# A change to a kernel

A Trainium2 kernel in raw Bass. Each change is traced through the code before it is run; then its result is given, and at the end why.

## The inputs

From the reference program:

~~~python
D_MODEL = 1024
BATCH = 1
SEQ = 512
DEPTH = 1
HEAD_DIM = 64
N_HEADS = D_MODEL // HEAD_DIM
N_HEADS_A = N_HEADS // 2
N_HEADS_B = N_HEADS - N_HEADS_A
DILATED_CONFIGS = ((128, 1), (512, 4), (2048, 16))
BLOCK = 128
KV_RANK = D_MODEL // 8
IDX_HEADS = 8
IDX_DIM = 64
IDX_SCALE = (IDX_HEADS * IDX_DIM) ** -0.5
TOPK_MAX = 256
D_FF = -(-8 * D_MODEL // (3 * 256)) * 256
EPS = 1e-6
SPLITS = (N_HEADS_A * HEAD_DIM, N_HEADS_A * HEAD_DIM, N_HEADS_A * HEAD_DIM,
          N_HEADS_B * HEAD_DIM, KV_RANK,
          IDX_HEADS * IDX_DIM, IDX_DIM, IDX_HEADS)
D_IN = sum(SPLITS)
D_MIX = 2 * D_MODEL
D_CONV = D_MIX // 2
D_LRU = D_MIX - D_CONV
CONV_GROUPS = 8
LRU_HEADS = 8
LRU_HEAD_DIM = D_LRU // LRU_HEADS
CONV_KERNEL = 31
SHORT_CONV = 4
LRU_C = 8.0
D_IN_2 = 3 * D_CONV + 2 * D_LRU
_drawn_inputs = setup_inputs
def setup_inputs(seed=0):
    out = dict(first_inputs(seed))
    for name, value in second_inputs(seed + 1).items():
        if name != "x":
            out[name + "_2"] = value
    return out
def setup_inputs(seed=0):
    import zlib
    import numpy as np
    out = dict(_drawn_inputs(seed))
    spreads = {}
    factors = {'b_ada': 3.321,
     'g_attn': 3.475,
     'kv_norm_g': 8.0,
     'g_ffn': 8.0,
     'dw_b_2': 6.475,
     'cln_g_2': 3.789,
     'cln_b_2': 8.0,
     'pw2_b_2': 7.011,
     'br_2': 46.048,
     'bi_2': 8.0}
    for name, (base, spread) in spreads.items():
        noise = np.random.default_rng([zlib.crc32(name.encode()), seed]).standard_normal(out[name].shape)
        drawn = base * np.exp(spread * noise) if base else spread * noise
        out[name] = __import__('jax').numpy.asarray(drawn.astype(out[name].dtype))
    for name, factor in factors.items():
        out[name] = (out[name] * factor).astype(out[name].dtype)
    return out
~~~

## The kernel

This version passes the check below. Parts that the changes do not touch are left out, as marked.

~~~python
from contextlib import ExitStack
import concourse.bass as bass
from concourse import mybir
F32 = mybir.dt.float32
F32R = mybir.dt.float32r
ALU = mybir.AluOpType
ACT = mybir.ActivationFunctionType
P = 128
T = 512
TT = T // P
D = 1024
KD = D // P
D_FF = 2816
KF = D_FF // P
HD = 64
# ... lines 16 to 19 left out
NCOL = 256
CONV = 31
SHORT = 4
PADV, PADL = CONV - 1, SHORT - 1
# ... lines 24 to 26 left out
N_IN = len(W_IN_COLS)
C_OUT = N_IN
C_GU = C_OUT + 4
C_DOWN = C_GU + 2 * (D_FF // NCOL)
# ... lines 31 to 34 left out
C_END = C_OUT2 + 4
ADA1, ADA2 = 24, 12
ADA_FIRST = 8
ADA_WINDOW = {0: 3, 1: 3, 2: 3, 3: 0, 4: 2, 5: 2}
# ... lines 39 to 49 stand in the diff
ADA_ITEMS = KD + 1
LRU_SLOT = 10
MEAN_AFTER, VAR_AFTER, SPREAD_AFTER = 1, 3, 4
LN_CHUNKS = (3,)
RES_AT = (3, 5, 7)
WARM = 4
TAPS_V, TAPS_LX, TAPS_BEFORE = 31, 16, 26
TAPS_A, TAPS_B = (10, 10, 10, 10), (10, 10, 10, 18)
VECS = [("b_ada", 48), ("mod_b_2", 24), ("g_attn", 8), ("g_ffn", 8), ("g_final", 8), ("norm_g_2", 8),
        ("final_g_2", 8), ("cln_g_2", 8), ("cln_b_2", 8), ("pw2_b_2", 8), ("sc_b_2", 8), ("dw_b_2", 8),
        ("br_2", 8), ("bi_2", 8), ("lam_2", 8), ("sc_w_2", 32), ("pad", 48), ("dw_w_2", 248)]
VROW = {}
_at = 0
for _name, _n in VECS:
# ... lines 64 to 69 stand in the diff
        def fixed(name, shape, dt=F32, at=None):
            n = 4
            for s in shape[1:]:
                n *= s
            if at is None:
                at = offset[0]
                offset[0] += (n + 63) // 64 * 64
                assert offset[0] <= nc.sbuf_usable_end, (name, offset[0])
            return nc.alloc_sbuf_tensor_at(name, shape, dt, offset=at), at
        def sem(name):
            return ctx.enter_context(nc.semaphore(name))
        xT, _ = fixed("xT", [P, KD, T])
        act_hi, at_hi = fixed("act_hi", [P, KD, T], F32R)
        act_lo, at_lo = fixed("act_lo", [P, KD, T], F32R)
        w_stage = [fixed(f"w_stage{b}", [P, KD, NCOL])[0] for b in range(2)]
        w_hi = [fixed(f"w_hi{b}", [P, KD, NCOL], F32R)[0] for b in range(2)]
        w_lo = [fixed(f"w_lo{b}", [P, KD, NCOL], F32R)[0] for b in range(2)]
        tmp = [fixed(f"tmp{b}", [P, T])[0] for b in range(4)]
        rstd, _ = fixed("rstd", [P, T])
        ident, _ = fixed("ident_sb", [P, P])
        ones, _ = fixed("ones", [P, P])
        vcol, _ = fixed("vcol", [P, 512])
        mod, _ = fixed("mod", [P, 72])
        scale1, _ = fixed("scale1", [P, 4, KD])
        c_sb, _ = fixed("c_sb", [P, 2, KD])
        c_act, _ = fixed("c_act", [P, 2, KD])
        eps, _ = fixed("eps", [P, 1])
        lam_t, _ = fixed("lam_t", [P, 8, KD])
# ... lines 98 to 103 stand in the diff
        ckv_ss, _ = fixed("ckv_ss", [P, 3, TT])
        region = offset[0]
        dist, _ = fixed("dist_sb", [P, T])
        maskA, _ = fixed("maskA_sb", [P, T])
        causal, _ = fixed("causal_sb", [P, 2, P])
        ada_bufs = [fixed(f"ada_stage{b}", [P, KD, NCOL])[0] for b in range(2)]
        ada_acc = [fixed(f"ada_acc{b}", [P, 2, NCOL])[0] for b in range(2)]
        qaT, at_qa = fixed("qaT", [P, 4, T])
        kaT, at_ka = fixed("kaT", [P, 4, T])
        va, at_va = fixed("va", [P, TT, T])
        qbT, at_qb = fixed("qbT", [P, 4, T])
        x_nat, _ = fixed("x_nat", [P, TT, D], at=at_qa)
        at_score = offset[0]
        score = [None] + [fixed(f"score{i}", [P, P * (i + 1)])[0] for i in range(1, TT)]
        work = [None] + [fixed(f"work{i}", [P, P * (i + 1)])[0] for i in range(1, TT)]
# ... lines 119 to 127 stand in the diff
        ckv, at_ckv = fixed("ckv", [P, TT, P])
        ckvT, _ = fixed("ckvT", [P, T])
        wuk, _ = fixed("wuk", [P, 4, P])
        wuv, at_wuv = fixed("wuv", [P, NH, HD])
        probsT, at_probsT = map(list, zip(*[fixed(f"probsT{b}", [P, TT, P]) for b in range(2)]))
        ada_acc += [fixed(f"ada_acc{b + 2}", [P, 2, NCOL], at=at_probsT[b])[0] for b in range(2)]
        probsT.append(fixed("probsT2", [P, TT, P], at=at_ki)[0])
        comb, at_comb = zip(*[fixed(f"comb{b}", [P, T]) for b in range(2)])
# ... lines 136 to 141 stand in the diff
        ff_hi, _ = fixed("ff_hi", [P, KF, T], F32R)
        ff_lo, _ = fixed("ff_lo", [P, KF, T], F32R)
        ada2_stage, _ = fixed("ada2_stage", [P, KD, NCOL])
        ada2_acc, _ = fixed("ada2_acc", [P, NCOL])
# ... lines 146 to 150 left out
        cgate, _ = fixed("cgate", [P, KD, T])
        wr, _ = fixed("wr_sb", [P, 8, P])
        wi, _ = fixed("wi2_sb", [P, 8, P])
        decay = [fixed(f"decay{m}", [P, T])[0] for m in range(2)]
        hidden = [fixed("hidden0", [P, T])[0], rstd]
        lru_hi, _ = fixed("lru_hi", [P, KD, T], F32R, at=at_lgate)
        lru_lo, _ = fixed("lru_lo", [P, KD, PADL + 1 + T], F32R, at=at_l)
        ln_hi, _ = fixed("ln_hi", [P, KD, T], F32R, at=at_v)
        ln_lo, _ = fixed("ln_lo", [P, KD, T], F32R, at=at_conv)
        o_nat, _ = fixed("o_nat", [P, TT, D], at=at_v)
        bank = [ctx.enter_context(nc.psum_tensor(f"bank{b}", [P, 512], F32)) for b in range(8)]
        def col(name, j):
            c = VROW[name] + j
            return vcol[:, c:c + 1]
        def modc(j):
            return mod[:, j:j + 1]
        SH1, SC1, GA1, SH2, SC2, GA2, SH3, SC3, GA3 = (KD * j for j in range(9))
        s_c = sem("c_loaded")
# ... lines 169 to 175 stand in the diff
        s_hi = sem("w_hi_ready")
# ... lines 177 to 183 stand in the diff
        s_adamm = sem("ada_acc_used")
        s_mod = sem("mod_ready")
        s_set = sem("dve_set")
        s_cact = sem("c_act_ready")
        s_vt = sem("vectors_turned")
# ... lines 189 to 194 stand in the diff
        s_gsqused = sem("gained_squares_added")
        s_col = sem("column_sums_ready")
        s_mq = sem("second_mean_square_ready")
        s_diag = sem("diagonal_ready")
        s_diag1 = sem("second_diagonal_ready")
        s_spread = sem("rstd_spread")
# ... lines 201 to 203 left out
        s_sd = sem("deviation_ready")
        s_u = sem("scaled_ready")
        s_ahi = sem("act_hi_ready")
        s_alo = sem("act_lo_ready")
        s_acc = sem("in_acc_ready")
# ... lines 209 to 277 left out
        s_lam = sem("lam_step")
        s_lama = sem("lam_act")
        s_ot = sem("out_turned")
# ... lines 281 to 286 stand in the diff
            engine.wait_ge(s_ada[ADA_BUF[c]], 16 * ada_use(c))
        def w_cols(w, k0, kn, c0):
            return w.rearrange("(k p) c -> p k c", p=P)[:, k0:k0 + kn, bass.ds(c0, NCOL)]
        @block.sync
        def _(sp):
            def w_dma(n, src, half=None):
                b = n % 2 if half is None else half[0]
                if half is None:
                    if n >= 2:
                        sp.wait_ge(s_lo, n - 1)
                else:
                    sp.wait_ge(s_lo, n - 1)
                kn, cn = src.shape[1], src.shape[2]
                sp.dma_start(w_stage[b][:, 0:kn, 0:cn], src).then_inc(s_stage[b], 16)
            def ada_dma(c):
                if ada_use(c) > 1:
                    last = max(o for o in range(c) if ADA_BUF[o] == ADA_BUF[c])
                    if last in ADA_PE:
                        sp.wait_ge(s_adadir, ADA_PE.index(last) + 1)
                    else:
                        sp.wait_ge(s_adaacc, ADA_ORD[last] + 1)
                elif ADA_BUF[c] == 3:
                    sp.wait_ge(s_xt, KD)
                w, j = (a["w_ada"], c) if c < ADA1 else (a["mod_w_2"], c - ADA1)
                src = w.rearrange("(p t) c -> p t c", t=KD)[:, :, j * NCOL:(j + 1) * NCOL]
# ... lines 312 to 345 stand in the diff
            sp.dma_start(maskA[:], a["maskA"]).then_inc(s_const, 16)
            sp.dma_start(causal[:], a["causal"]).then_inc(s_const, 16)
            sp.dma_start(kvg[:], a["kv_norm_g"].to_broadcast([P, P])).then_inc(s_const, 16)
            ada_dma(ADA_FIRST + 2)
            ada_dma(ADA_FIRST + 3)
            c = ADA_FIRST + 4
            w_in_dma(2)
            w_in_dma(3)
            for n in range(N_IN - 4):
                if n < len(ADA_WINDOW) - 1:
                    end = ADA_FIRST + sum(ADA_WINDOW[m] for m in range(n + 2))
                    for c in range(c, end):
                        ada_dma(c)
# ... lines 359 to 364 stand in the diff
            w_dma(C_OUT, w_cols(a["w_out"], 0, KD, 0))
            w_dma(C_OUT + 1, w_cols(a["w_out"], 0, KD, NCOL))
            for c in range(ADA_ATT, ADA_LOOP):
                ada_dma(c)
            w_dma(C_OUT + 2, w_cols(a["w_out"], 0, KD, 2 * NCOL))
            w_dma(C_OUT + 3, w_cols(a["w_out"], 0, KD, 3 * NCOL))
            def stream(n0, steps, srcs, first=0):
                per = len(srcs)
                with sp.Fori(first, first + steps) as j:
                    for q, src in enumerate(srcs):
                        w_dma(j * per + (n0 + q - first * per), src(j), half=((n0 + q) % 2,))
            sp.wait_ge(s_res, 1)
            with sp.Fori(2, KF // 2 + 2) as j:
                w_dma(j * 2 + (C_GU - 4), w_cols(a["w_gu"], 0, KD, j * NCOL - 2 * NCOL), half=(C_GU % 2,))
                w_dma(j * 2 + (C_GU - 3), w_cols(a["w_gu"], 0, KD, j * NCOL + (D_FF - 2 * NCOL)), half=((C_GU + 1) % 2,))
                sp.wait_ge(s_adaacc, j + (ADA_DVE - 2))
                sp.dma_start(ada2_stage[:], a["mod_w_2"].rearrange("(p t) c -> p t c", t=KD)[
                    :, :, bass.ds(j * NCOL + (ADA_LOOP - ADA1 - 2) * NCOL, NCOL)]).then_inc(s_adaloop, 16)
# ... lines 383 to 398 left out
            for s in range(2 * TT):
                half, t = divmod(s, TT)
                cols = slice(half * D // 2, (half + 1) * D // 2)
                sp.wait_ge(s_on, s + 1)
                sp.dma_start(out[t * P:(t + 1) * P, cols], o_nat[:, t, cols]).then_inc(s_out, 16)
            sp.wait_ge(s_out, 16 * 2 * TT)
        @block.gpsimd
        def _(pool):
            def lo(n, b):
                pool.wait_ge(s_hi, n + 1)
                nc.gpsimd.tensor_tensor(w_lo[b][:], w_stage[b][:], w_hi[b][:].bitcast(F32),
                                        ALU.subtract).then_inc(s_lo, 1)
            slopes = [2.0 ** (-8.0 * (g + 1.0) / 16) for g in range(16)]
            def make_table(g):
# ... lines 413 to 418 left out
                m = nc.gpsimd.tensor_scalar(table[g % 2][:], dist[:], float(slopes[2 * h + kind]), 0.0, ALU.mult, ALU.add)
                if kind == 0:
                    m.then_inc(s_tabm, 1)
# ... lines 422 to 428 stand in the diff
                    make_table(0)
                    make_table(1)
            for g in range(2, NH):
                make_table(g)
            for h in range(NH):
                make_table(NH + h)
                pool.wait_ge(s_tab, NH + h + 1)
                for i in range(TT):
# ... lines 437 to 442 left out
                    if i == 0:
                        nc.gpsimd.tensor_tensor(comb[s % 2][:, 0:n], t, causal[:, 0, :], ALU.add).then_inc(s_comb, 1)
                    else:
                        nc.gpsimd.tensor_tensor(comb[s % 2][:, 0:n], t, work[i][:], ALU.add).then_inc(s_comb, 1)
# ... lines 447 to 456 left out
            for p in range(KD // 2):
# ... lines 458 to 463 left out
                for k in (2 * p, 2 * p + 1):
                    pool.wait_ge(s_lhi, k + 1)
                    nc.gpsimd.tensor_tensor(lru_lo[:, k, 0:T], hidden[k % 2][:], lru_hi[:, k, :].bitcast(F32),
                                            ALU.subtract).then_inc(s_llo, 1)
# ... lines 468 to 471 left out
        def _(pe):
            def chunk_ready(n):
                pe.wait_ge(s_lo, n + 1)
            def normed_parts(j, k):
                pe.wait_ge(s_alo, KD * j + k + 1)
            def tile(dst, b, cols, n_k, rhs_hi, rhs_lo, first=True, last=True, wait=None):
                for k in range(n_k):
                    if wait:
                        wait(k)
                    wh, wl = w_hi[b][:, k, cols], w_lo[b][:, k, cols]
                    pe.matmul(dst, wh, rhs_hi(k), start=(first and k == 0), stop=False)
# ... lines 483 to 490 stand in the diff
                        pe.matmul(dst, wh, act_hi[:, k, :], start=(k == 0), stop=False)
                        pe.matmul(dst, wh, act_lo[:, k, :], start=False, stop=False)
                        mm = pe.matmul(dst, wl, act_hi[:, k, :], start=False, stop=(k == KD - 1))
                        if k == KD - 1:
                            mm.then_inc(ready, 1)
            def tile_tokens(dst, b, cols, t, wait=None):
                ts = slice(t * P, (t + 1) * P)
                for k in range(KD):
# ... lines 499 to 503 left out
                    mm = pe.matmul(dst, al, w_hi[b][:, k, cols], start=False, stop=(k == KD - 1))
                return mm
            norms = [0]
            def column_sums(more=None):
                norms[0] += 1
                pe.wait_ge(s_sqused, (KD - 1) * norms[0])
                if more is not None:
                    pe.wait_ge(s_gsqused, KD - 1)
                for g, src in enumerate((rstd, more) if more is not None else (rstd,)):
                    for t in range(TT):
# ... lines 514 to 532 stand in the diff
                for m in range(2):
# ... lines 534 to 571 stand in the diff
            def acc_bank():
                if t_acc[0] >= 4:
                    pe.wait_ge(s_free, t_acc[0] - 3 + (t_acc[0] - 4 >= 5))
                b = bank[t_acc[0] % 4]
                t_acc[0] += 1
                return b
            pairs = list(enumerate(PAIRS))
# ... lines 579 to 592 left out
            ada_at = [ADA_FIRST]
            def ada_next(count):
                for _ in range(count):
                    ada_products(ada_at[0])
                    ada_at[0] += 1
            for n in range(N_IN):
                chunk_ready(n)
# ... lines 600 to 610 stand in the diff
                        dst = acc_bank()
                        for t in (2 * tp, 2 * tp + 1):
                            mm = tile_tokens(dst[:, (t % 2) * NCOL:(t % 2 + 1) * NCOL], b, slice(0, NCOL), t)
                        mm.then_inc((s_acc, s_wused)[tp], 1)
                else:
                    for m in range(2):
                        tile(acc_bank()[:], b, slice(m * P, (m + 1) * P), KD, hi, lo).then_inc((s_acc, s_wused)[m], 1)
                        ada_next(ADA_AFTER.get(t_acc[0] - 1, 0))
                        if (n, m) == (2, 0):
                            pe.wait_ge(s_free, 4)
                            for t in range(TT):
                                mm = pe.transpose(bank[6][:, t * P:(t + 1) * P], ckvT[:, t * P:(t + 1) * P], ident[:])
                            mm.then_inc(s_ckvt, 1)
                        if (n, m) == (3, 0):
                            pe.wait_ge(s_free, 7)
                            for t in range(TT):
                                mm = pe.transpose(bank[5][:, t * 8:(t + 1) * 8], wiT[HD:HD + 8, t * P:(t + 1) * P],
                                                  ident[HD:HD + 8, HD:HD + 8])
                            mm.then_inc(s_wiT, 1)
                        if n >= 3:
                            logits()
                        if (n, m) == (5, 1):
                            pe.wait_ge(s_ckv, CKV_STEPS)
                            for t in range(TT):
                                mm = pe.transpose(bank[6][:, t * P:(t + 1) * P], ckv[:, t, :], ident[:])
# ... lines 636 to 641 left out
            O_BANK, T_BANK = (7, 1), (6, 0)
# ... lines 643 to 660 left out
            def turn(s):
# ... lines 662 to 665 left out
                for kb in range(i + 1):
                    mm = pe.transpose(bank[T_BANK[s % 2]][:, kb * P:(kb + 1) * P], probs[s % 4][:, kb * P:(kb + 1) * P], ident[:])
                mm.then_inc(s_t, 1)
            def weigh(s):
# ... lines 670 to 679 left out
                for kb in range(i + 1):
                    if kind == "A":
                        half = slice(HD * (h % 2), HD * (h % 2) + HD)
                        lhs, dst = va[:, kb, h * HD:(h + 1) * HD], o[half, qs]
                    else:
                        lhs, dst = ckv[:, kb, :], o[:, qs]
                    mm = pe.matmul(dst, lhs, probsT[s % 3][:, kb, :], start=(kb == 0), stop=(kb == i))
# ... lines 687 to 695 left out
            def first_out(k):
# ... lines 697 to 699 left out
                b, cols = C_OUT % 2, slice(0, P)
# ... lines 701 to 745 left out
            RES = [0]
# ... lines 747 to 848 left out
            with pe.Fori(0, 2) as j:
                for q in range(2):
                    b = (C_PW2 + q) % 2
                    pe.wait_ge(s_lo, j * 2 + (C_PW2 + q + 1))
                    for m in range(2):
                        pe.wait_ge(s_res, 3 * KD - 3 + 2 * q + m)
                        pe.wait_ge(s_yc, j * 4 + (2 * q + m + 1))
                        tile(bank[2 * q + m][:], b, slice(m * P, (m + 1) * P), KD,
                             lambda k: ln_hi[:, k, :], lambda k: ln_lo[:, k, :],
                             wait=(lambda k: pe.wait_ge(s_lnlo, k + 1)) if (q, m) == (0, 0) else None).then_inc((s_pacc, s_wused)[m], 1)
# ... lines 859 to 865 left out
            for s in range(2 * TT):
# ... lines 867 to 871 left out
                for q in range(4):
                    k = 4 * half + q
                    mm = pe.transpose(bank[s % 4][:, q * P:(q + 1) * P], xT[:, k, t * P:(t + 1) * P], ident[:])
                mm.then_inc(s_ot, 1)
        @block.scalar
        def _(act):
            def hi_part(n, b, half):
                act.wait_ge(s_stage[b], half * 16 + 16)
                if not isinstance(n, int) or n >= 2:
                    act.wait_ge(s_wused, n - 1)
# ... lines 882 to 893 stand in the diff
                j = norms[0]
                nc.scalar.activation(nothing[:, 4:5], eps[:, 0:1], ACT.Sqrt)
                for k in range(KD):
                    ready(k)
                    if k >= 3:
                        act.wait_ge(s_sqused, (KD - 1) * (j - 1) + k - 2)
                    nc.scalar.activation((tmp[k % 2] if k else rstd)[:], (src or xT)[:, k, :], ACT.Square).then_inc(s_sq, 1)
                    if gains:
                        if k >= 2:
                            act.wait_ge(s_gsqused, k - 1)
                        nc.scalar.activation(tmp[3 if k else 2][:], xT[:, k, :], ACT.Square, scale=col(gains, k)).then_inc(s_gsq, 1)
                if between:
                    between()
                act.wait_ge(s_col, j)
                nc.scalar.activation(cols[:, 0, :], bank[4][:, 0:TT], ACT.Sqrt, bias=eps[:, 0:1], scale=1.0 / D).then_inc(s_sd, 1)
                if gains:
                    act.wait_ge(s_mq, 1)
                    nc.scalar.activation(cols[:, 4, :], cols[:, 3, :], ACT.Sqrt, bias=eps[:, 0:1], scale=1.0 / D).then_inc(s_sd, 1)
            splits = [0]
            def act_hi_parts(shift):
                j = splits[0]
                splits[0] += 1
# ... lines 916 to 926 stand in the diff
                if last:
                    act.wait_ge(s_wused, n + 1)
                else:
                    firsts[0] += 1
                    act.wait_ge(s_acc, firsts[0])
            def take(n, last, dst, src, scale=1.0):
                t = tiles[0]
                arrived(n, last)
                i = nc.scalar.activation(dst, src(bank[t % 4]), ACT.Copy, scale=scale)
# ... lines 936 to 998 left out
            O_BANK, T_BANK = (7, 1), (6, 0)
            n_items = len(ITEMS)
            def exponentials(s):
# ... lines 1002 to 1005 left out
                nc.scalar.activation(probs[s % 4][:, 0:n], tmp[s % 2][:, 0:n], ACT.Exp, bias=negmax[:, s:s + 1],
                                     scale=-1.0, accum_out=expsum[:, s:s + 1]).then_inc(s_exp, 1)
# ... lines 1008 to 1114 left out
            for slot in range(KD, C_LRU - C_IN2):
                n = C_IN2 + slot
                dst, func, lead = ((l_pad, ACT.Copy, PADL), (lgate, ACT.Silu, 0), (cgate, ACT.Silu, 0))[(slot - KD) // 4]
# ... lines 1118 to 1141 left out
            squares(lambda k: act.wait_ge(s_cen, k + 1), conv, between=chunks_to_var)
            for k in range(KD):
# ... lines 1144 to 1148 left out
                nc.scalar.activation(tmp[2 + k % 2][:], tmp[k % 2][:], ACT.Silu, bias=col("cln_b_2", k)).then_inc(s_lns, 1)
# ... lines 1150 to 1155 left out
            squares(last_tile)
            for s in range(2 * TT):
                half, t = divmod(s, TT)
                act.wait_ge(s_ot, s + 1)
                nc.scalar.activation(o_nat[:, t, half * 512:(half + 1) * 512], bank[s % 4][:], ACT.Copy).then_inc(s_on, 1)
        @block.vector
        def _(dve):
# ... lines 1163 to 1169 stand in the diff
                acc = ada_acc[ADA_ACC[o]]
                if t == KD:
                    dve.wait_ge(s_adastep, steps[0])
                    V.tensor_tensor(acc[:, 0, :], acc[:, 0, :], acc[:, 1, :], ALU.add).then_inc(s_adaacc, 1)
                    return
                if t == 0:
                    ada_wait(dve, c)
                    last = [q for q in range(o) if ADA_ACC[q] == ADA_ACC[o]]
                    if last:
                        dve.wait_ge(s_adamm, last[-1] + 1)
                src, w = ada_stage[c][:, t, :], c_act[:, 0 if c < ADA1 else 1, t:t + 1]
                dst = acc[:, t % 2, :]
# ... lines 1182 to 1188 left out
            def ada(c):
                for t in range(KD + 1):
                    ada_step(c, t)
            dve.wait_ge(s_cact, 1)
            norms = [0]
            def add_squares(k, gained=False):
                j = norms[0] + 1
                if k == 0:
                    return
                dve.wait_ge(s_sq, KD * (j - 1) + k + 1)
                if k >= 2:
                    dve.wait_ge(s_sqused, (KD - 1) * (j - 1) + k - 1)
                V.tensor_tensor(rstd[:], rstd[:], tmp[k % 2][:], ALU.add).then_inc(s_sqused, 1)
                if gained:
                    dve.wait_ge(s_gsq, k + 1)
                    if k >= 2:
                        dve.wait_ge(s_gsqused, k - 1)
                    V.tensor_tensor(tmp[2][:], tmp[2][:], tmp[3][:], ALU.add).then_inc(s_gsqused, 1)
            sds, links = [0], [0]
            def link(i):
                links[0] += 1
                i.then_inc(s_colstep, 1)
                dve.wait_ge(s_colstep, links[0])
            def diagonal(dst, c, ready):
                for t in range(TT):
                    V.tensor_scalar(dst[:, t * P:(t + 1) * P], ident[:], cols[:, c, t:t + 1], None, ALU.mult).then_inc(ready, 1)
            def rstd_columns():
                norms[0] += 1
                sds[0] += 1
                dve.wait_ge(s_sd, sds[0])
                link(V.reciprocal(cols[:, 1, :], cols[:, 0, :]))
                diagonal(rstd, 1, s_diag)
            def rstd_columns_2():
                norms[0] += 1
                dve.wait_ge(s_sd, sds[0] + 1)
                link(V.reciprocal(cols[:, 1, :], cols[:, 0, :]))
                link(V.tensor_tensor(cols[:, 2, :], cols[:, 1, :], cols[:, 1, :], ALU.mult))
                V.tensor_tensor(cols[:, 3, :], cols[:, 2, :], bank[4][:, TT:2 * TT], ALU.mult).then_inc(s_mq, 1)
                diagonal(tmp[2], 1, s_diag1)
                sds[0] += 2
                dve.wait_ge(s_sd, sds[0])
# ... lines 1230 to 1232 left out
            splits = [0]
            def normed(slot, shift, rstd):
                j = splits[0]
                splits[0] += 1
                for k in range(KD + 1):
                    if k < KD:
                        if k >= 2:
                            dve.wait_ge(s_alo, KD * j + k - 1)
                        V.scalar_tensor_tensor(tmp[k % 2][:], xT[:, k, :], scale1[:, slot, k:k + 1], rstd[:],
                                               ALU.mult, ALU.mult).then_inc(s_u, 1)
                    if k >= 1:
# ... lines 1244 to 1270 stand in the diff
                    if not pairs:
                        return
                    s, (i, h) = pairs.pop(0)
# ... lines 1274 to 1278 left out
                    else:
                        dve.wait_ge(s_score, s)
                        V.scalar_tensor_tensor(score[i][:], relu[s % 2][:, 0:n], w, score[i][:], ALU.mult, ALU.add).then_inc(s_score, 1)
            c = ADA_FIRST
            for n in range(6):
# ... lines 1284 to 1286 left out
                if n == 3:
                    dve.wait_ge(s_ckvn, 1)
                    for t in range(TT):
                        V.tensor_tensor_reduce(tmp[2][:, t * P:(t + 1) * P], ckv[:, t, :], ckv[:, t, :], 1.0, 0.0,
                                               ALU.mult, ALU.add, ckv_ss[:, 0, t:t + 1]).then_inc(s_ckv, 1)
# ... lines 1292 to 1330 left out
            O_BANK, T_BANK = (7, 1), (6, 0)
# ... lines 1332 to 1578 left out
VROWS = (128, 80, 128, 120)
# ... lines 1580 to 1621 left out
~~~

## The check

Each version is built for the chip and then run in the instruction-level simulator with its race detector on. The run must end, and the outputs must be finite and agree with the reference within bounds. A version can fail by a data race, a semaphore race, a deadlock, NaN or inf, wrong values, a read of memory that it has not written, or a refusal by the build. The simulator fills memory that was never written with NaN and refuses most reads of bytes that still belong to an earlier tile. The race detector takes semaphore waits and drains, with what follows from them, as order. Queue order serves between TensorE's matmuls and transposes, except in the row-tile case below; on another engine it does not order a compute instruction's write after an earlier compute instruction's read, whatever the distance. It also counts as data races, when nothing orders them, two engines on one PSUM bank and 32-partition quadrant, reads included; two matmuls from different row tiles of one tiling mode into one bank and quadrant; and two Pool instructions in which different Q7 cores both read or both write the same 16 partitions, the cores being counted from each operand's start partition. A wait on an engine's compute instruction covers its earlier compute instructions. Most reads of SBUF or PSUM bytes last written under another tensor's name are refused, padding included.

## Change 1, to the kernel above

~~~diff
--- before.py
+++ after.py
@@ -39,11 +39,12 @@
 ADA_AFTER = {2: 0, 3: 1, 4: 2, 5: 1, 6: 2, 7: 1, 8: 2, 9: 1, 10: 1, 11: 1, 12: 1}
 ADA_ATT = ADA_FIRST + sum(ADA_WINDOW.values())
 ADA_LOOP = ADA_ATT + 4
-ADA_BUF = [0, 1, 2, 4, 5, 6, 7, 8] + [n % 4 for n in range(ADA_ATT - ADA_FIRST)] + [0, 1, 0, 1]
+ADA_PAIRS = ((0, 4), (1, 5), (2, 6), (3, 7))
+ADA_PE = [c for pair in ADA_PAIRS for c in pair]
+ADA_BUF = [0, 2, 5, 7, 1, 4, 6, 8] + [n % 4 for n in range(ADA_ATT - ADA_FIRST)] + [0, 1, 0, 1]
 ITEMS = [(kind, h, i) for kind in "AB" for h in range(NH) for i in range(TT)]
 PAIRS = [(i, h) for i in range(1, TT) for h in range(NH)]
 PAIRS_PER_TILE = 4
-ADA_PE = list(range(0, ADA_FIRST, 2))
 ADA_ORD = {c: n for n, c in enumerate(c for c in range(ADA1 + ADA2) if c not in ADA_PE)}
 ADA_DVE = ADA_ORD[ADA_LOOP]
 ADA_ACC = [o % 4 if o < ADA_ORD[ADA_ATT] else o % 2 for o in range(ADA_DVE)]
@@ -64,6 +65,7 @@
     VROW[_name] = _at
     _at += _n
 NVEC_DMAS = len(VECS) - 1 + 1
+SETS = 8
 def build(nc, a, out):
     with ExitStack() as ctx:
         offset = [nc.sbuf_base + (-nc.sbuf_base) % 64]
@@ -98,6 +100,7 @@
         wi_sb, _ = fixed("wi_sb", [P, TT, 8])
         negmax, at_negmax = fixed("negmax", [P, 64])
         cols, _ = fixed("norm_columns", [P, 8, TT], at=at_negmax)
+        fourths, _ = fixed("fourths", [P, 1], at=at_negmax + 192)
         expsum, _ = fixed("expsum", [P, 64])
         expinv, at_expinv = fixed("expinv", [P, 64])
         nothing, _ = fixed("nothing", [P, 8], at=at_expinv)
@@ -119,9 +122,6 @@
         probs = tmp[2:4] + [fixed(f"probs{b}", [P, T], at=at_score + 2048 * b)[0] for b in range(2)]
         top8 = [None] + [fixed(f"top8_{i}", [P, 8])[0] for i in range(1, TT)]
         qiT, at_qi = fixed("qiT", [P, 4, T])
-        for b, at in enumerate((at_va, at_ka, at_qb, at_qi, at_hi, at_hi + 4 * KD * NCOL, at_lo), start=2):
-            ada_bufs.append(fixed(f"ada_stage{b}", [P, KD, NCOL], at=at)[0])
-        ada_stage = [ada_bufs[b] for b in ADA_BUF]
         qlatT = [fixed(f"qlatT{b}", [P, T], at=at_qi + 2048 * b)[0] for b in range(2)]
         olat = [fixed(f"olat{b}", [P, T], at=at_qi + 2048 * (2 + b))[0] for b in range(2)]
         kiT, at_ki = fixed("kiT", [P, T])
@@ -136,6 +136,11 @@
         relu = [fixed(f"relu{b}", [P, T], at=at_comb[b])[0] for b in range(2)]
         table = [fixed(f"table{b}", [P, T])[0] for b in range(2)]
         kvg, _ = fixed("kvg", [P, P])
+        for b, at in enumerate((at_va, at_ka, at_qb, at_qi, at_score, at_ki, at_probsT[0]), start=2):
+            ada_bufs.append(fixed(f"ada_stage{b}", [P, KD, NCOL], at=at)[0])
+        ada_stage = [ada_bufs[b] for b in ADA_BUF]
+        x_sq, _ = fixed("x_squared", [P, TT, D], at=at_lo)
+        ada_row = [ada_acc[o % 2][:, o // 2 % 2, :] for o in range(4)]
         wiT, _ = fixed("wiT", [P, T], at=at_comb[0])
         vrow, _ = fixed("vrow", [P, 4, P], at=at_wuv)
         offset[0] = region
@@ -169,7 +174,7 @@
         s_ident = sem("ident_loaded")
         s_const = sem("constants_loaded")
         s_vec = sem("vector_rows_loaded")
-        s_x = sem("x_loaded")
+        s_x = [sem(f"x_loaded{t}") for t in range(TT)]
         s_late = sem("head_weights_loaded")
         s_lruw = sem("lru_weights_loaded")
         s_stage = [sem(f"w_stage_loaded{b}") for b in range(2)]
@@ -177,7 +182,10 @@
         s_lo = sem("w_lo_ready")
         s_wused = sem("w_used")
         s_ada = [sem(f"ada_loaded{b}") for b in range(9)]
-        s_adadir = sem("ada_chunk_by_pe")
+        s_adadir = sem("ada_rows_summed")
+        s_rowsb = sem("ada_rows_copied")
+        s_rowmm = sem("ada_rows_turned")
+        s_mod1 = sem("first_mod_ready")
         s_adaloop = sem("ada_loop_loaded")
         s_adastep = sem("ada_step")
         s_adaacc = sem("ada_acc_ready")
@@ -189,6 +197,8 @@
         s_vcol = sem("vcol_ready")
         s_xt = sem("x_turned")
         s_xTr = sem("xT_ready")
+        s_xTo = sem("xT_odd_ready")
+        s_xsq = sem("x_squared")
         s_sq = sem("squares_ready")
         s_sqused = sem("squares_used")
         s_gsq = sem("gained_squares_ready")
@@ -281,6 +291,20 @@
         s_on = sem("out_copied")
         s_out = sem("out_stored")
         block = ctx.enter_context(nc.Block())
+        def vec_parts():
+            parts = []
+            for name, n in VECS:
+                if name == "pad":
+                    continue
+                src = a[name].rearrange("(r c) -> r c", c=P)
+                r0, done = VROW[name], 0
+                while done < n:
+                    tile, row = divmod(r0 + done, P)
+                    m = min(n - done, P - row)
+                    parts.append((vrow[row:row + m, tile, :], src[done:done + m, :]))
+                    done += m
+            assert len(parts) == NVEC_DMAS
+            return parts
         def ada_use(c):
             return ADA_BUF[:c + 1].count(ADA_BUF[c])
         def ada_wait(engine, c):
@@ -312,34 +336,19 @@
                 sp.dma_start(ada_stage[c][:], src).then_inc(s_ada[ADA_BUF[c]], 16)
             sp.dma_start(c_sb[:, 0, :], a["c"].rearrange("o (p t) -> (o p) t", t=KD)).then_inc(s_c, 16)
             sp.dma_start(c_sb[:, 1, :], a["c_2"].rearrange("o (p t) -> (o p) t", t=KD)).then_inc(s_c, 16)
-            for c in range(3):
-                ada_dma(c)
             sp.dma_start(ident[:], a["ident"]).then_inc(s_ident, 16)
             for t in range(TT):
-                sp.dma_start(x_nat[:, t, :], a["x"][t * P:(t + 1) * P, :]).then_inc(s_x, 16)
-            nvec = 0
-            for name, n in VECS:
-                if name == "pad":
-                    continue
-                src = a[name].rearrange("(r c) -> r c", c=P)
-                r0, done = VROW[name], 0
-                while done < n:
-                    tile, row = divmod(r0 + done, P)
-                    m = min(n - done, P - row)
-                    sp.dma_start(vrow[row:row + m, tile, :], src[done:done + m, :]).then_inc(s_vec, 16)
-                    nvec += 1
-                    done += m
-            assert nvec == NVEC_DMAS, nvec
-            for c in range(3, ADA_FIRST - 2):
-                ada_dma(c)
+                sp.dma_start(x_nat[:, t, :], a["x"][t * P:(t + 1) * P, :]).then_inc(s_x[t], 16)
             def w_in_dma(n):
                 c0 = W_IN_COLS[n]
                 cn = min(NCOL, a["w_in"].shape[1] - c0)
                 w_dma(n, a["w_in"].rearrange("(k p) c -> p k c", p=P)[:, :, c0:c0 + cn])
             w_in_dma(0)
-            ada_dma(ADA_FIRST - 2)
-            ada_dma(ADA_FIRST - 1)
+            ada_dma(ADA_PE[0])
+            ada_dma(ADA_PE[1])
             w_in_dma(1)
+            for c in ADA_PE[2:]:
+                ada_dma(c)
             ada_dma(ADA_FIRST)
             ada_dma(ADA_FIRST + 1)
             sp.dma_start(dist[:], a["dist"]).then_inc(s_const, 16)
@@ -359,6 +368,7 @@
                     c = end
                 if n == 3:
                     sp.wait_ge(s_vt, 1)
+                    sp.wait_ge(s_adadir, ADA_FIRST)
                     sp.dma_start(wuk[:], a["w_uk"].rearrange("(g e) d r -> (e d) g r", e=2)).then_inc(s_late, 16)
                     sp.dma_start(wuv[:], a["w_uv"].rearrange("h r d -> r h d")).then_inc(s_late, 16)
                 w_in_dma(n + 4)
@@ -422,7 +432,7 @@
                     pool.wait_ge(s_tabm, h + 1)
                     m = nc.gpsimd.tensor_tensor(table[g % 2][:], table[g % 2][:], maskA[:], ALU.add)
                 m.then_inc(s_tab, 1)
-            for n in range(C_OUT + 2):
+            for n in range(2, C_OUT + 2):
                 lo(n, n % 2)
                 if n == 5:
                     pool.wait_ge(s_const, 16 * NCONST)
@@ -483,8 +493,8 @@
                     pe.matmul(dst, wh, rhs_lo(k), start=False, stop=False)
                     mm = pe.matmul(dst, wl, rhs_hi(k), start=False, stop=(last and k == n_k - 1))
                 return mm
-            def abreast(tiles, j):
-                for k in range(KD):
+            def abreast(tiles, j, ks=range(KD)):
+                for k in ks:
                     normed_parts(j, k)
                     for dst, b, cols, ready in tiles:
                         wh, wl = w_hi[b][:, k, cols], w_lo[b][:, k, cols]
@@ -514,19 +524,17 @@
                         mm = pe.matmul(bank[4][:, g * TT + t:g * TT + t + 1], src[:, t * P:(t + 1) * P], ones[:, 0:1],
                                        start=True, stop=True)
                 mm.then_inc(s_col, 1)
-                if norms[0] > 1:
-                    keep_warm(WARM // 2)
+                keep_warm(WARM // 2)
             def keep_warm(count):
                 for _ in range(count):
                     pe.matmul(bank[6][:, 0:P], ones[:], ones[:], start=True, stop=True)
             def spread(more=None):
-                pe.wait_ge(s_diag, TT * norms[0])
+                pe.wait_ge(s_diag, TT * (norms[0] + 1))
                 mm = pe.matmul(bank[4][:], ones[:], rstd[:], start=True, stop=True).then_inc(s_spread, 1)
                 if more is not None:
                     pe.wait_ge(s_diag1, TT)
                     pe.matmul(bank[5][:], ones[:], more[:], start=True, stop=True).then_inc(s_spread1, 1)
-                if norms[0] > 1:
-                    keep_warm(WARM)
+                keep_warm(WARM)
             def ada_products(c, bank=bank[7]):
                 o = ADA_ORD[c]
                 pe.wait_ge(s_adaacc, o + 1)
@@ -534,38 +542,47 @@
                     mm = pe.matmul(bank[:, 2 * c + m:2 * c + m + 1],
                                    ada_acc[ADA_ACC[o]][:, 0, m * P:(m + 1) * P], ones[:, 0:1], start=True, stop=True)
                 mm.then_inc(s_adamm, 1)
-            def ada_direct(c):
+            def ada_rows(o):
+                c = ADA_PE[o]
                 ada_wait(pe, c)
-                pe.wait_ge(s_cact, 1)
+                if o >= 2:
+                    pe.wait_ge(s_rowsb, o - 1)
+                for t in range(KD):
+                    r = 32 * (t % 4)
+                    mm = pe.matmul(bank[5 + o % 2][r:r + 1, 0:NCOL], c_act[:, 0, t:t + 1], ada_stage[c][:, t, :],
+                                   start=(t < 4), stop=(t >= 4))
+                mm.then_inc(s_adadir, 1)
+            def ada_turn(o):
+                pe.wait_ge(s_rowsb, o + 1)
                 for m in range(2):
-                    for t in range(KD):
-                        mm = pe.matmul(bank[7][:, 2 * c + m:2 * c + m + 1], ada_stage[c][:, t, m * P:(m + 1) * P],
-                                       c_act[:, 0, t:t + 1], start=(t == 0), stop=(t == KD - 1))
-                mm.then_inc(s_adadir, 1)
-            ada_direct(0)
-            ada_direct(2)
-            pe.wait_ge(s_set, 2)
+                    c = 2 * ADA_PE[o] + m
+                    mm = pe.matmul(bank[7][:, c:c + 1], ada_row[o % 4][:, m * P:(m + 1) * P], fourths[:],
+                                   start=True, stop=True)
+                mm.then_inc(s_rowmm, 1)
+            def ada_pair(j):
+                ada_rows(2 * j)
+                ada_rows(2 * j + 1)
+                ada_turn(2 * j)
+                ada_turn(2 * j + 1)
+            pe.wait_ge(s_set, SETS)
             pe.wait_ge(s_ident, 16)
-            pe.wait_ge(s_vec, 16 * NVEC_DMAS)
-            for q, rows in enumerate(VROWS):
-                mm = pe.transpose(bank[4][:, q * P:q * P + rows], vrow[0:rows, q, :], ident[0:rows, 0:rows])
-            mm.then_inc(s_vt, 1)
-            pe.wait_ge(s_x, 16 * TT)
+            for t in range(TT):
+                pe.wait_ge(s_x[t], 16)
             for k in range(KD):
                 if k >= 4:
-                    pe.wait_ge(s_xTr, k - 3)
+                    pe.wait_ge(s_xTr if k % 2 == 0 else s_xTo, (k - 4) // 2 + 1)
                 for t in range(TT):
                     mm = pe.transpose(bank[k % 4][:, t * P:(t + 1) * P], x_nat[:, t, k * P:(k + 1) * P], ident[:])
                 mm.then_inc(s_xt, 1)
-            ada_products(1)
-            ada_direct(4)
-            ada_products(3)
-            ada_direct(6)
-            pe.wait_ge(s_vcol, 2)
-            column_sums()
-            ada_products(5)
-            ada_products(7)
-            spread()
+            pe.wait_ge(s_diag, TT)
+            pe.matmul(bank[4][:], ones[:], rstd[:], start=True, stop=True).then_inc(s_spread, 1)
+            pe.wait_ge(s_vec, 16 * NVEC_DMAS)
+            for q, rows in enumerate(VROWS):
+                mm = pe.transpose(bank[6][:, q * P:q * P + rows], vrow[0:rows, q, :], ident[0:rows, 0:rows])
+            mm.then_inc(s_vt, 1)
+            pe.wait_ge(s_vcol, 3)
+            pe.wait_ge(s_cact, 1)
+            ada_pair(0)
             hi = lambda k: act_hi[:, k, :]
             lo = lambda k: act_lo[:, k, :]
             t_acc = [0]
@@ -600,11 +617,14 @@
                 b = n % 2
                 if n == 0:
                     chunk_ready(1)
-                    dst = [acc_bank()[:] for _ in range(3)]
-                    abreast([(dst[0], 0, slice(0, P), s_acc), (dst[1], 0, slice(P, 2 * P), s_wused),
-                             (dst[2], 1, slice(P, 2 * P), s_acc)], 0)
+                    dst = [acc_bank()[:] for _ in range(4)]
+                    for j in range(len(ADA_PAIRS)):
+                        if j + 1 < len(ADA_PAIRS):
+                            ada_pair(j + 1)
+                        abreast([(dst[0], 0, slice(0, P), s_acc), (dst[1], 0, slice(P, 2 * P), s_wused),
+                                 (dst[2], 1, slice(P, 2 * P), s_acc), (dst[3], 1, slice(0, P), s_wused)], 0, (2 * j, 2 * j + 1))
                 elif n == 1:
-                    tile(acc_bank()[:], b, slice(0, P), KD, hi, lo).then_inc(s_wused, 1)
+                    ada_next(ADA_AFTER[2])
                     ada_next(ADA_AFTER[3])
                 elif n >= 9:
                     for tp in range(2):
@@ -882,12 +902,20 @@
                 nc.scalar.activation(w_hi[b][:], w_stage[b][:], ACT.Copy).then_inc(s_hi, 1)
             act.wait_ge(s_c, 32)
             nc.scalar.activation(c_act[:], c_sb[:], ACT.Silu).then_inc(s_cact, 1)
-            act.wait_ge(s_vt, 1)
-            nc.scalar.activation(vcol[:, 0:208], bank[4][:, 0:208], ACT.Copy).then_inc(s_vcol, 1)
-            nc.scalar.activation(vcol[:, 256:504], bank[4][:, 256:504], ACT.Copy).then_inc(s_vcol, 1)
-            for k in range(KD):
+            for n, (dst, src) in enumerate(vec_parts()):
+                nc.scalar.dma_start(dst, src).then_inc(s_vec, 16)
+            act.wait_ge(s_set, SETS)
+            for t in range(TT):
+                act.wait_ge(s_x[t], 16)
+                nc.scalar.activation(x_sq[:, t, :], x_nat[:, t, :], ACT.Square, accum_out=cols[:, 7, t:t + 1]).then_inc(s_xsq, 1)
+            act.wait_ge(s_xsq, TT)
+            nc.scalar.activation(cols[:, 0, :], cols[:, 7, :], ACT.Sqrt, bias=eps[:, 0:1], scale=1.0 / D).then_inc(s_sd, 1)
+            for k in range(0, KD, 2):
                 act.wait_ge(s_xt, k + 1)
                 nc.scalar.activation(xT[:, k, :], bank[k % 4][:], ACT.Copy).then_inc(s_xTr, 1)
+            act.wait_ge(s_vt, 1)
+            nc.scalar.activation(vcol[:, 0:208], bank[6][:, 0:208], ACT.Copy).then_inc(s_vcol, 1)
+            nc.scalar.activation(vcol[:, 256:504], bank[6][:, 256:504], ACT.Copy).then_inc(s_vcol, 1)
             norms = [0]
             def squares(ready, src=None, gains=None, between=None):
                 norms[0] += 1
@@ -916,11 +944,19 @@
                 for k in range(KD):
                     act.wait_ge(s_u, KD * j + k + 1)
                     nc.scalar.activation(act_hi[:, k, :], tmp[k % 2][:], ACT.Identity, bias=modc(shift + k)).then_inc(s_ahi, 1)
-            act.wait_ge(s_set, 2)
-            squares(lambda k: act.wait_ge(s_xTr, k + 1), between=lambda: hi_part(0, 0, 0))
+            hi_part(0, 0, 0)
             hi_part(1, 1, 0)
-            act.wait_ge(s_mod, 2)
-            act_hi_parts(SH1)
+            splits[0] += 1
+            for j in range(len(ADA_PAIRS)):
+                for o in (2 * j, 2 * j + 1):
+                    act.wait_ge(s_adadir, o + 1)
+                    if o >= 4:
+                        act.wait_ge(s_rowmm, o - 3)
+                    nc.scalar.activation(ada_row[o % 4], bank[5 + o % 2][:, 0:NCOL], ACT.Copy).then_inc(s_rowsb, 1)
+                act.wait_ge(s_mod1, 2 * j + 2)
+                for k in (2 * j, 2 * j + 1):
+                    act.wait_ge(s_u, k + 1)
+                    nc.scalar.activation(act_hi[:, k, :], tmp[k % 2][:], ACT.Identity, bias=modc(SH1 + k)).then_inc(s_ahi, 1)
             tiles = [0]
             firsts = [0]
             def arrived(n, last):
@@ -1163,7 +1199,13 @@
             V = nc.vector
             dve.memset(eps[:], EPS).then_inc(s_set, 1)
             dve.memset(ones[:], 1.0).then_inc(s_set, 1)
-            dve.wait_ge(s_set, 2)
+            dve.memset(fourths[:], 0.0).then_inc(s_set, 1)
+            dve.wait_ge(s_set, 3)
+            for r in range(0, P, 32):
+                dve.memset(fourths[r:r + 1, :], 1.0).then_inc(s_set, 1)
+            dve.memset(bank[5][:, 0:NCOL], 0.0).then_inc(s_set, 1)
+            assert SETS == 8
+            dve.wait_ge(s_set, SETS)
             steps = [0]
             def ada_step(c, t):
                 o = ADA_ORD[c]
@@ -1244,27 +1286,48 @@
                         dve.wait_ge(s_ahi, KD * j + k)
                         V.scalar_tensor_tensor(act_lo[:, k - 1, :], tmp[(k - 1) % 2][:], modc(shift + k - 1),
                                                act_hi[:, k - 1, :].bitcast(F32), ALU.add, ALU.subtract).then_inc(s_alo, 1)
-            ada(1)
-            ada(3)
-            for k in range(KD):
-                add_squares(k)
-            ada(5)
-            ada(7)
-            rstd_columns()
+            sds[0] += 1
+            dve.wait_ge(s_sd, sds[0])
+            link(V.reciprocal(cols[:, 1, :], cols[:, 0, :]))
+            dve.wait_ge(s_ident, 16)
+            diagonal(rstd, 1, s_diag)
+            for k in range(1, KD, 2):
+                dve.wait_ge(s_xt, k + 1)
+                V.tensor_copy(xT[:, k, :], bank[k % 4][:]).then_inc(s_xTo, 1)
+            for n in range(2):
+                dve.wait_ge(s_hi, n + 1)
+                V.tensor_tensor(w_lo[n][:], w_stage[n][:], w_hi[n][:].bitcast(F32), ALU.subtract).then_inc(s_lo, 1)
             dve.wait_ge(s_vcol, 2)
-            dve.wait_ge(s_adadir, len(ADA_PE))
-            dve.wait_ge(s_adamm, ADA_FIRST - len(ADA_PE))
+            V.memset(bank[6][:, 0:NCOL], 0.0).then_inc(s_vcol, 1)
             nm = [0]
             def fold(gain, sc, slot):
                 nm[0] += 1
                 V.scalar_tensor_tensor(scale1[:, slot, :], mod[:, sc:sc + KD], 1.0,
                                        vcol[:, VROW[gain]:VROW[gain] + KD], ALU.add, ALU.mult).then_inc(s_mod, 1)
-            V.tensor_tensor(mod[:, 0:16], bank[7][:, 0:16], vcol[:, 0:16], ALU.add).then_inc(s_mod, 1)
-            dve.wait_ge(s_mod, 1)
-            fold("g_attn", SC1, 0)
-            dve.wait_ge(s_mod, 2)
+            halves = lambda t, j: t[:, 0:2 * KD].rearrange("p (s k) -> p s k", s=2)[:, :, 2 * j:2 * j + 2]
             dve.wait_ge(s_spread, 1)
-            normed(0, SH1, bank[4])
+            dve.wait_ge(s_xTr, KD // 2)
+            dve.wait_ge(s_xTo, KD // 2)
+            splits[0] += 1
+            for j in range(len(ADA_PAIRS)):
+                ks = slice(2 * j, 2 * j + 2)
+                dve.wait_ge(s_rowmm, 2 * j + 2)
+                V.tensor_tensor(halves(mod, j), halves(bank[7], j), halves(vcol, j), ALU.add).then_inc(s_mod1, 1)
+                dve.wait_ge(s_mod1, 2 * j + 1)
+                V.scalar_tensor_tensor(scale1[:, 0, ks], mod[:, SC1 + 2 * j:SC1 + 2 * j + 2], 1.0,
+                                       vcol[:, VROW["g_attn"] + 2 * j:VROW["g_attn"] + 2 * j + 2], ALU.add, ALU.mult).then_inc(s_mod1, 1)
+                dve.wait_ge(s_mod1, 2 * j + 2)
+                for k in (2 * j, 2 * j + 1):
+                    if k >= 2:
+                        dve.wait_ge(s_alo, k - 1)
+                    V.scalar_tensor_tensor(tmp[k % 2][:], xT[:, k, :], scale1[:, 0, k:k + 1], bank[4][:],
+                                           ALU.mult, ALU.mult).then_inc(s_u, 1)
+                for k in (2 * j, 2 * j + 1):
+                    dve.wait_ge(s_ahi, k + 1)
+                    V.scalar_tensor_tensor(act_lo[:, k, :], tmp[k % 2][:], modc(SH1 + k),
+                                           act_hi[:, k, :].bitcast(F32), ALU.add, ALU.subtract).then_inc(s_alo, 1)
+            nm[0] += 1
+            V.memset(nothing[:, 5:6], 0.0).then_inc(s_mod, 2)
             pairs = list(enumerate(PAIRS))
             def scores_sum(count):
                 for _ in range(count):
~~~

### Trace

1. The hunks in order.
 - Constants: `ADA_PAIRS`, `ADA_PE = [0,4,1,5,2,6,3,7]`, `ADA_BUF[0:8] = [0,2,5,7,1,4,6,8]`, `SETS = 8`.
 - SBUF: `fourths` at `at_negmax + 192`; staging buffers 6 to 8 re-placed; `x_sq` on `at_lo`; `ada_row` as views of `ada_acc[0:2]`.
 - Semaphores: `s_x` becomes four; `s_rowsb`, `s_rowmm`, `s_mod1`, `s_xTo`, `s_xsq` are new.
 - `vec_parts`; SP order; vector rows loaded from the scalar queue; SP waits `s_adadir` 8 before `wuk`.
 - Pool `lo` starts at 2. PE: `abreast` in parts, `keep_warm` unconditional, `spread` count, `ada_rows`/`ada_turn`, start order, four tiles in `n == 0`.
 - ACT: squares of `x_nat`, even `xT`, row copies. DVE: memsets, odd `xT`, `w_lo` 0 and 1, paired normalisation, a memset with `s_mod` 2.

2. Placement. A stage is 8·256·4 = 8192 bytes. `va`, `kaT`, `qbT` and `qiT` are 8192 each. At `at_score` stand 4608 + 4608 = 9216. At `at_ki` stand `kiT`, `ckv`, `ckvT`, `wuk`, 2048 each, so the stage ends where `wuv`/`vrow` begins. At `at_probsT[0]` stand two `probsT` and two `comb`, 8192. The only first-use clash is buffer 3 with the second half of `x_nat`. It is first used by c = 11, behind `sp.wait_ge(s_xt, KD)`. Does that also cover the new ACT read of `x_nat`? PE's k = 4 transpose waits `s_xTr` 1, whose ACT copy stands after `act.wait_ge(s_xsq, TT)`. So it does.

3. Reuse of the overlaid bytes. `wuk` is loaded after `s_adadir` 8. `vrow` is read before `s_vt`, which SP awaits before `wuv`. ACT has waited `s_adadir` 8 and DVE `s_rowmm` 8 before either goes on to the projections, so their later writes into `kiT`, `qiT`, `score`, `ada_acc[2]` follow every PE stage read. `x_sq` is written by ACT before `s_sd`, and DVE writes `act_lo` after `s_sd`. `fourths` lies at bytes 192 to 196, past `cols` (128 bytes); `negmax` column 48 reuses it only after the turns.

4. Stage reloads. c = 8 (buffer 0): last is 0, index 0, wait 1. c = 9 (buffer 1): last is 4, index 1, wait 2. c = 10 (buffer 2): last is 1, index 2, wait 3. `ada_rows(o)` increments `s_adadir` in the order of `ADA_PE`, so these fit. `ADA_ORD[8]` is now 0 and `ADA_ACC[0]` is buffer 0 with no `last`; could `ada(8)` overwrite an `ada_row` still in use? DVE has by then waited `s_rowmm` 8. Closed.

5. Set-up counts. The memsets are eps, ones, `fourths` (3), four ones, bank 5: 8 = `SETS`. The rewrite of `fourths` waits 3. Parts: 17 names plus one split of `dw_w_2` at row 384 give 18 = `NVEC_DMAS`. `s_vec` now comes from the scalar queue alone and is awaited in full.

6. Start. ACT squares each row tile with `accum_out=cols[:, 7, t:t+1]`, waits for its own `s_xsq`, then takes the root. DVE waits `s_sd` 1, links the reciprocal, waits `s_ident` and forms the diagonal. Transposes: k = 4 waits `s_xTr` 1, k = 5 `s_xTo` 1, k = 7 `s_xTo` 2; each is the previous reader of the same bank. ACT reads banks 0 and 2, DVE 1 and 3. PE waits `s_diag` only after the transposes, while DVE needs nothing from PE to supply it, so no cycle forms.

7. Unwritten PSUM? `ada_row` copies all 128 partitions of `bank[5 + o % 2][:, 0:NCOL]` though the products write only partitions 0, 32, 64, 96. Bank 5 is zeroed before `s_set` 8. Bank 6 holds vector transposes; ACT copies them (`s_vcol` 2), DVE zeroes 0:256 (`s_vcol` 3), and PE waits 3 before `ada_pair(0)`. The rest stays zero, since the Trainium skill's PSUM page says inactive partitions of a written quadrant keep their data.

8. Row products. t = 0 to 3 start in quadrants 0 to 3, t = 4 to 7 add. Does one start clear another group? The zero region is bank by quadrant on that page, so four groups in four quadrants are independent. All use K = 128, thus one row tile and column tiles 0/32/64/96, which the TensorE page of the Trainium skill allows. `fourths` is one exactly on those rows, so `ada_turn` sums the four partials. Columns 2c, 2c+1 for the pair (j, j+4) are 2j, 2j+1, 8+2j, 9+2j, exactly what `halves` selects.

9. Handshakes. `ada_rows(o)` for o ≥ 2 waits `s_rowsb` o−1, the copy of o−2. ACT for o ≥ 4 waits `s_rowmm` o−3, the turn of o−4. Trip j = 0: PE turns 0 and 1, `s_rowmm` 2; DVE adds, folds, forms `s_u` 1, 2; ACT makes `act_hi` 0, 1; DVE makes `act_lo`. PE's `ada_pair(1)` needs `s_rowsb` 3, which ACT issues after `s_u` 2, none of it needing PE. Trip 3 ends at `s_rowmm` 8, `s_mod1` 8, `s_alo` 8.

10. Bank 7 collision? DVE reads it at trip j while PE might turn pair j+1. That turn needs `s_rowsb` 2j+3, whose ACT copy follows `act.wait_ge(s_mod1, 2 * j + 2)`, and the DVE read precedes that increment. Ordered. Bank 4 is written before `s_spread` 1 and read before `s_alo` 8.

11. Same-engine hazards on DVE. `mod` is awaited by `s_mod1` 2j+1, `scale1` by 2j+2, `xT` odd by `s_xTo` 4; `tmp` for k ≥ 2 waits `s_alo` k−1; the `act_lo` read of `tmp` follows `s_u` to `s_ahi`. The add takes one PSUM input only. All SBUF inputs start at partition 0.

12. Weights. Two increments of `s_lo` now come from DVE, the rest from Pool. Could Pool's third come first? `lo(2)` needs `s_hi` 3; ACT's chunk 2 needs `s_wused` 1; PE gives that after `chunk_ready(1)`, which is `s_lo` 2. Ordered. Tiles 0 to 3 increment acc, wused, acc, wused, the same mapping as before; `abreast` still starts at k = 0 and stops at 7. Banks 0 to 3 are free because `s_alo` 1 follows DVE's waits `s_xTr` 4 and `s_xTo` 4.

13. Norm counts. The first norm no longer goes through `squares`, `column_sums` or `rstd_columns`, so ACT, PE and DVE `norms` all start one lower together, and `s_sq`, `s_sqused`, `s_col` lose one round with them. `s_diag` keeps its first `TT`, hence `TT * (norms[0] + 1)`. `s_sd` and `s_colstep` keep theirs through `sds` and `links`. `ada_next(ADA_AFTER[2])` is 0. The later norms stand partly in lines left out.

14. `s_mod`. The old code gave 2 increments; the new memset gives 2 with `nm[0]` at 1, so later counts hold. Is an increment of 2 on a compute instruction accepted? The Trainium skill's overview gives 1 as the compute increment. No printed line shows a refusal, so this stays a small open risk. The column written, `nothing[:, 5:6]`, is apart from ACT's column 4.

15. SP cycle? Up to `ada_dma(8)` SP waits for nothing; c = 8 needs `ada_rows(0)`, which needs `s_vcol` 3, hence `s_hi` 2 on DVE, hence chunks 0 and 1, both issued already.

16. No fault is met. The riskiest access is DVE's read of bank 7 beside the next turns, closed by `act.wait_ge(s_mod1, 2 * j + 2)`. What remains open is the increment of 2 and the hidden later norms. The forecast is a pass.

Verdict before the run: it passes the check (chance of passing: 77 in 100).

### Result

The version passed the check. It also gave the right result on a Trainium2 chip.

## Why change 1 passed

A near version failed with a semaphore race:

~~~text
SemaphoreRace: Activation (I-4756) waits for semaphore $104 x_loaded >= 16, which can be met by SP (I-160) (incremented it to 16) and also by SP (I-163) (incremented it to 64): on hardware the wait may pass after either.
~~~

From that version to this one:

~~~diff
--- before.py
+++ after.py
@@ -140,5 +140,5 @@
             ada_bufs.append(fixed(f"ada_stage{b}", [P, KD, NCOL], at=at)[0])
         ada_stage = [ada_bufs[b] for b in ADA_BUF]
-        x_sq, _ = fixed("x_squared", [P, D], at=at_lo)
+        x_sq, _ = fixed("x_squared", [P, TT, D], at=at_lo)
         ada_row = [ada_acc[o % 2][:, o // 2 % 2, :] for o in range(4)]
         wiT, _ = fixed("wiT", [P, T], at=at_comb[0])
@@ -175,5 +175,5 @@
         s_const = sem("constants_loaded")
         s_vec = sem("vector_rows_loaded")
-        s_x = sem("x_loaded")
+        s_x = [sem(f"x_loaded{t}") for t in range(TT)]
         s_late = sem("head_weights_loaded")
         s_lruw = sem("lru_weights_loaded")
@@ -339,5 +339,5 @@
             sp.dma_start(ident[:], a["ident"]).then_inc(s_ident, 16)
             for t in range(TT):
-                sp.dma_start(x_nat[:, t, :], a["x"][t * P:(t + 1) * P, :]).then_inc(s_x, 16)
+                sp.dma_start(x_nat[:, t, :], a["x"][t * P:(t + 1) * P, :]).then_inc(s_x[t], 16)
             def w_in_dma(n):
                 c0 = W_IN_COLS[n]
@@ -567,5 +567,6 @@
             pe.wait_ge(s_set, SETS)
             pe.wait_ge(s_ident, 16)
-            pe.wait_ge(s_x, 16 * TT)
+            for t in range(TT):
+                pe.wait_ge(s_x[t], 16)
             for k in range(KD):
                 if k >= 4:
@@ -906,6 +907,6 @@
             act.wait_ge(s_set, SETS)
             for t in range(TT):
-                act.wait_ge(s_x, 16 * (t + 1))
-                nc.scalar.activation(x_sq[:], x_nat[:, t, :], ACT.Square, accum_out=cols[:, 7, t:t + 1]).then_inc(s_xsq, 1)
+                act.wait_ge(s_x[t], 16)
+                nc.scalar.activation(x_sq[:, t, :], x_nat[:, t, :], ACT.Square, accum_out=cols[:, 7, t:t + 1]).then_inc(s_xsq, 1)
             act.wait_ge(s_xsq, TT)
             nc.scalar.activation(cols[:, 0, :], cols[:, 7, :], ACT.Sqrt, bias=eps[:, 0:1], scale=1.0 / D).then_inc(s_sd, 1)
~~~

The easiest place to break was the load of `x_nat`. The change lets ACT square each row tile as soon as that tile arrives, so four DMAs in flight need four separate completions. The version keeps this right with `s_x = [sem(f"x_loaded{t}") for t in range(TT)]`, `.then_inc(s_x[t], 16)` on the load and `act.wait_ge(s_x[t], 16)` on ACT: each semaphore has one increment and each wait one way to be met. PE, which needs all four tiles, waits on each in turn.

The near version kept one `s_x` and waited `16 * (t + 1)`. Its message names an Activation wait for `x_loaded >= 16` that the SP DMA I-160 or the SP DMA I-163 can meet, the latter taking the count to 64. The DMA page of the Trainium skill gives the rule: DMAs in flight finish in no fixed order, and increments of a later one can fill an earlier one's count. The old kernel's single wait, `16 * TT`, needed the full total, so order did not matter there.

The other difference, `x_sq` with a slice per `t`, keeps four ACT writes off the same bytes; the message shown does not reach it.

The trace in hindsight. The forecast was right. No single step decided it; the trace closed the bank, stage and handshake risks, but step 6 took the per-tile loads as given and never set the four semaphores against a shared one, the point on which the near version failed. Step 1 lists them without judgement. Step 15 holds: buffers 0, 2, 5, 7, 1, 4, 6, 8 are all first uses and none is 3, so SP waits for nothing before `ada_dma(8)`. Step 9's "none of it needing PE" is too strong: ACT's third row copy also waits `s_adadir` 3, from PE's `ada_rows(2)`, but PE issues that before the turn that needs the copy, so the step's conclusion holds. The pass settles step 14's doubt about `.then_inc(s_mod, 2)` for the build, and step 13's about the later norms, which rested on lines left out.

To carry over. When a consumer is changed from one wait for all of several DMAs to a wait per DMA, check that each DMA in flight has its own semaphore, since partial counts on a shared one do not say which DMA landed.
